# A change to a kernel

A Trainium2 kernel in raw Bass. Each change is traced through the code before it is run; then its result is given, and at the end why.

## The inputs

From the reference program:

~~~python
D_MODEL = 1024
BATCH = 1
SEQ = 1024
DEPTH = 2
DEC_BATCH = 8
DEC_SEQ = 16
PAST_LEN = 128
CHUNK = 64
N_HEADS = 16
HEAD_DIM = D_MODEL // N_HEADS
N_A_LAYERS = DEPTH // 2
N_B_LAYERS = DEPTH - N_A_LAYERS
BAND_CHUNKS = 8
BAND_PAST = BAND_CHUNKS * CHUNK
REL_CLIP = 128
N_REL = 2 * REL_CLIP + 1
D_FF = ((8 * D_MODEL // 3 + 255) // 256) * 256
Q_BLOCK = 128
EPS = 1e-6
NEG_INF = -1e30
kernel_name = "fox_yoco_chunkband_stream_step"
_drawn_inputs = setup_inputs
def setup_inputs(seed: int = 0) -> dict:
    key = jax.random.key(seed)
    ks = jax.random.split(key, 24)
    f32 = jnp.float32
    d_in = D_MODEL ** -0.5
    b_len = min(BAND_PAST, PAST_LEN)
    nrm = lambda k, shape, s: jax.random.normal(k, shape, f32) * s
    return {
        "x_prompt": nrm(ks[0], (BATCH, SEQ, D_MODEL), 1.0),
        "x_sample": nrm(ks[1], (DEC_BATCH, DEC_SEQ, D_MODEL), 1.0),
        "cache_a_k": nrm(ks[2], (N_A_LAYERS, DEC_BATCH, PAST_LEN, N_HEADS, HEAD_DIM), 1.0),
        "cache_a_v": nrm(ks[3], (N_A_LAYERS, DEC_BATCH, PAST_LEN, N_HEADS, HEAD_DIM), 1.0),
        "cache_a_logf": jax.nn.log_sigmoid(3.0 + nrm(ks[4], (N_A_LAYERS, DEC_BATCH, PAST_LEN, N_HEADS), 1.0)),
        "cache_b_k": nrm(ks[5], (DEC_BATCH, b_len, N_HEADS, HEAD_DIM), 1.0),
        "cache_b_v": nrm(ks[6], (DEC_BATCH, b_len, N_HEADS, HEAD_DIM), 1.0),
        "g_attn": 1.0 + nrm(ks[7], (DEPTH, D_MODEL), 0.02),
        "w_a_in": nrm(ks[8], (N_A_LAYERS, D_MODEL, 3 * D_MODEL + N_HEADS), d_in),
        "b_a_f": 3.0 + nrm(ks[9], (N_A_LAYERS, N_HEADS), 0.5),
        "w_a_out": nrm(ks[10], (N_A_LAYERS, D_MODEL, D_MODEL), d_in),
        "w_b_q": nrm(ks[11], (N_B_LAYERS, D_MODEL, D_MODEL), d_in),
        "rel_bias": nrm(ks[12], (N_B_LAYERS, N_HEADS, N_REL), 0.5),
        "w_b_out": nrm(ks[13], (N_B_LAYERS, D_MODEL, D_MODEL), d_in),
        "g_kv": 1.0 + nrm(ks[14], (D_MODEL,), 0.02),
        "w_kv": nrm(ks[15], (D_MODEL, 2 * D_MODEL), d_in),
        "g_ffn": 1.0 + nrm(ks[16], (DEPTH, D_MODEL), 0.02),
        "w_gate_up": nrm(ks[17], (DEPTH, D_MODEL, 2 * D_FF), d_in),
        "w_down": nrm(ks[18], (DEPTH, D_FF, D_MODEL), D_FF ** -0.5),
        "g_final": 1.0 + nrm(ks[19], (D_MODEL,), 0.02),
    }
def setup_inputs(seed=0):
    import zlib
    import numpy as np
    out = dict(_drawn_inputs(seed))
    spreads = {}
    factors = {'g_attn': 2.803, 'g_kv': 2.877, 'g_ffn': 2.837, 'g_final': 2.835}
    for name, (base, spread) in spreads.items():
        noise = np.random.default_rng([zlib.crc32(name.encode()), seed]).standard_normal(out[name].shape)
        drawn = base * np.exp(spread * noise) if base else spread * noise
        out[name] = __import__('jax').numpy.asarray(drawn.astype(out[name].dtype))
    for name, factor in factors.items():
        out[name] = (out[name] * factor).astype(out[name].dtype)
    return out
~~~

## The kernel

This version passes the check below. Parts that the changes do not touch are left out, as marked.

~~~python
from contextlib import ExitStack
import concourse.bass as bass
from concourse import mybir
F32 = mybir.dt.float32
F32R = mybir.dt.float32r
ALU = mybir.AluOpType
ACT = mybir.ActivationFunctionType
P = 128
D = 1024
KC = D // P
HEADS = 16
HD = 64
PAIRS = HEADS // 2
QT = 8
NT = QT + 1
TOK = NT * P
STREAMS = 8
NEW = 16
CACHED = 128
KT = QT + STREAMS + 1
DFF = 2816
# ... lines 22 to 27 stand in the diff
BIG = 3.0e38
SCALE = HD ** -0.5
BAND_TILES = 4
REL = 128
NREL = 2 * REL + 1
TOEP = (BAND_TILES + 1) * P + P
def f32(ap):
    return ap.bitcast(F32)
# ... lines 36 to 39 left out
class Phase:
    def __init__(self, nc, name):
        self.nc, self.name, self.ctx, self.sems = nc, name, ExitStack(), []
    def sem(self, what):
        self.sems.append(self.nc.alloc_semaphore(f"{self.name}_{what}"))
        return self.sems[-1]
    def sb(self, what, shape, dt=F32):
        return self.ctx.enter_context(self.nc.sbuf_tensor(f"{self.name}_{what}", shape, dt))
    def ps(self, what, shape):
        return self.ctx.enter_context(self.nc.psum_tensor(f"{self.name}_{what}", shape, F32))
    def __enter__(self):
        return self
    def __exit__(self, *e):
        if self.sems and not any(e):
# ... lines 54 to 63 stand in the diff
                pool.memset(ident[:], 0.0).then_inc(made, 1)
                pool.wait_ge(made, 2)
                pool.affine_select(out=ident[:], in_=ident[:], compare_op=ALU.not_equal, fill=1.0,
                                   base=0, pattern=[[-1, P]], channel_multiplier=1).then_inc(made, 1)
def stream_mask(pool, ms, made):
    pool.memset(ms[:], 0.0).then_inc(made, 1)
    n = 1
    for view, width in ((ms[:, 0:STREAMS * CACHED].rearrange("p (b k) -> p b k", b=STREAMS), CACHED),
                        (ms[:, STREAMS * CACHED:].rearrange("p (b k) -> p b k", b=STREAMS), NEW)):
        pool.wait_ge(made, n)
        pool.affine_select(out=view, in_=view, compare_op=ALU.is_ge, fill=NEG, base=0,
                           pattern=[[-NEW, STREAMS], [0, width]], channel_multiplier=1).then_inc(made, 1)
        pool.wait_ge(made, n + 1)
        pool.affine_select(out=view, in_=view, compare_op=ALU.is_ge, fill=NEG, base=NEW - 1,
                           pattern=[[NEW, STREAMS], [0, width]], channel_multiplier=-1).then_inc(made, 1)
# ... lines 79 to 99 stand in the diff
        if t:
            act.wait_ge(self.squared, t)
        act.activation(self.sq[:], self.h[:, t, :], ACT.Square,
                       accum_out=self.ss[:, t:t + 1]).then_inc(self.squared, 1)
    def rsqrt(self, pool, t):
        pool.wait_ge(self.squared, t + 1)
        pool.tensor_scalar(self.ms[:, t:t + 1], self.ss[:, t:t + 1], 1.0 / D, EPS,
                           ALU.mult, ALU.add).then_inc(self.mean_ready, 1)
        pool.wait_ge(self.mean_ready, t + 1)
# ... lines 109 to 121 stand in the diff
            pe.wait_ge(self.low_ready, 2 * t)
        for half in range(2):
            for j in range(4):
                c = 4 * half + j
# ... lines 126 to 130 left out
        src = self.ptr[:, half, :].rearrange("p (c n) -> p c n", c=4)
        return self.xh[:, 4 * half:4 * half + 4, cols], self.xl[:, 4 * half:4 * half + 4, cols], src
    def high(self, act, t):
        for half in range(2):
            xh, _, src = self.views(half, t)
            act.wait_ge(self.turned, 2 * t + half + 1)
            act.activation(xh, src, ACT.Copy).then_inc(self.high_ready, 1)
    def low(self, dve, t):
        for half in range(2):
            xh, xl, src = self.views(half, t)
            dve.wait_ge(self.high_ready, 2 * t + half + 1)
            dve.tensor_tensor(xl, src, f32(xh), ALU.subtract).then_inc(self.low_ready, 1)
    def ready(self, pe, t):
        pe.wait_ge(self.low_ready, 2 * t + 2)
class Turned:
    def __init__(self, ph, src, xh, xl):
        self.src, self.xh, self.xl = src, xh, xl
# ... lines 148 to 155 stand in the diff
        pass
    def scaled(self, dve, t):
        pass
    def turn(self, pe, t):
        pass
    def fetch(self, sp, t):
        if t >= 2:
            sp.wait_ge(self.low_ready, t - 1)
        sp.dma_start(self.raw[:, t % 2], self.src[:, t * P:(t + 1) * P].rearrange("(c p) n -> p c n", p=P)
                     ).then_inc(self.loaded[t % 2], 16)
    def high(self, act, t):
        act.wait_ge(self.loaded[t % 2], 16 * (t // 2 + 1))
        act.activation(self.xh[:, :, t * P:(t + 1) * P], self.raw[:, t % 2], ACT.Copy).then_inc(self.high_ready, 1)
    def low(self, dve, t):
        dve.wait_ge(self.high_ready, t + 1)
        dve.tensor_tensor(self.xl[:, :, t * P:(t + 1) * P], self.raw[:, t % 2],
# ... lines 172 to 177 stand in the diff
    return pe.matmul(out, xl, wh, start=False, stop=last)
# ... lines 179 to 186 stand in the diff
        stage = [0] * NS
        turned = [0] * NTS
# ... lines 189 to 198 left out
    def chunks_of(eng, body):
        before = {k: [0] * len(v) for k, v in dmas_of("add").items()}
        for n, kind in enumerate(kinds):
            per = dmas_of(kind)
            body(Chunk(n, kind, before))
            before = {k: [b + per[k][x] for x, b in enumerate(v)] for k, v in before.items()}
    storing = "add" not in kinds
    turning = "q" in kinds or "k" in kinds
    with Phase(nc, name) as ph:
        xh = ph.sb("xh", [P, KC, TOK], F32R)
        xl = ph.sb("xl", [P, KC, TOK], F32R)
        with Phase(nc, name + "w") as pw:
            wraw = pw.sb("raw", [P, KC, WC])
            wh = pw.sb("h", [P, KC, WC], F32R)
            wl = pw.sb("l", [P, KC, WC], F32R)
            acc = pw.ps("acc", [P, 3, WC])
            ptr = pw.ps("ptr", [P, 2, WC])
# ... lines 216 to 223 stand in the diff
                stage = pw.sb("stage", [P, NS, WC])
                stored = [pw.sem(f"stored{i}") for i in range(NS)]
            if turning:
# ... lines 227 to 229 left out
                t_done, th_done, tl_done = pw.sem("t_done"), pw.sem("th_done"), pw.sem("tl_done")
                t_stored = [pw.sem(f"t_stored{i}") for i in range(NTS)]
            if "k" in kinds:
                ct = pw.ps("ct", [P, WC])
                craw = pw.sb("craw", [P, NCS, WC])
                ch = pw.sb("ch", [P, NCS, WC])
                cl = pw.sb("cl", [P, NCS, WC])
# ... lines 237 to 256 stand in the diff
                rows = slice(t * P, (t + 1) * P)
                for c in range(KC):
                    if t == 0:
                        pe.wait_ge(wl_ready, KC * n + c + 1)
# ... lines 261 to 265 left out
            def empty(eng, ck, t):
                n = ck.n
                eng.wait_ge(acc_ready, NT * n + t + 1)
                if storing:
                    before = ck.before["stage"][t % NS]
# ... lines 271 to 274 left out
                    if turning:
                        before = ck.before["turns"][0]
# ... lines 277 to 336 left out
            def leftover(eng, turned_part):
                if kinds[-1] in ("q", "k"):
                    before = {k: [sum(dmas_of(x)[k][i] for x in kinds) for i in range(len(v))]
                              for k, v in dmas_of("add").items()}
                    turned_part(eng, Chunk(chunks, "v", before), -1)
            with nc.Block() as block:
                @block.sync
# ... lines 344 to 356 stand in the diff
                        for dst, s in turned_stores(kind, i, t, th[:, t % NTS, :], tl[:, t % NTS, :]):
                            sp.dma_start(dst, s).then_inc(t_stored[t % NTS], 16)
                    turns = cturns = 0
                    pending = None
                    for n, kind in enumerate(kinds):
                        i = seen.setdefault(kind, 0)
                        seen[kind] += 1
                        if n + 1 < chunks:
                            sp.wait_ge(wl_ready, KC * (n + 1))
# ... lines 366 to 369 left out
                        for t in range(NT):
# ... lines 371 to 378 left out
                            if kind == "k" and t:
# ... lines 380 to 384 left out
                                if u + NCS < STREAMS:
                                    sp.dma_start(craw[:, u % NCS, :], cached(i, u + NCS)).then_inc(c_loaded[u % NCS], 16)
                            if kind in ("q", "k"):
                                pending = (kind, i, t)
# ... lines 389 to 394 stand in the diff
                        for i in range(NS):
                            if totals["stage"][i]:
                                sp.wait_ge(stored[i], 16 * totals["stage"][i])
# ... lines 398 to 400 left out
                    if "k" in kinds:
                        for i in range(NCS):
                            sp.wait_ge(c_stored[i], 16 * totals["cached"][i])
                @block.gpsimd
                def _(pool):
                    for t in range(NT):
                        src.rsqrt(pool, t)
                @block.scalar
# ... lines 409 to 415 stand in the diff
                            if first:
                                src.high(act, t)
# ... lines 418 to 424 stand in the diff
                                    after_tile(act, ck, t - 1, turned_high, cached_high)
                                    empty(act, ck, t)
# ... lines 427 to 446 stand in the diff
                                if t:
# ... lines 448 to 455 left out
                def _(pe):
                    def chunk(ck):
                        first = ck.n == 0
                        for t in range(NT):
                            if first:
                                if t == 0:
                                    src.turn(pe, 0)
                                if t + 1 < NT:
                                    src.turn(pe, t + 1)
                                src.ready(pe, t)
                            multiply(pe, ck.n, t)
                            if first and storing:
                                if t:
                                    after_tile(pe, ck, t - 1, turn_tile, turn_cached)
                                if t == NT - 1:
                                    after_tile(pe, ck, t, turn_tile, turn_cached)
                            elif storing:
                                after_tile(pe, ck, t, turn_tile, turn_cached)
                    chunks_of(pe, chunk)
# ... lines 475 to 481 stand in the diff
        wl = ph.sb("wl", [P, KC, HEADS], F32R)
        bf = ph.sb("bf", [HEADS, 1])
        clf = ph.sb("clf", [P, STREAMS, HEADS])
# ... lines 485 to 495 left out
        loaded, split, made = ph.sem("loaded"), ph.sem("split"), ph.sem("made")
# ... lines 497 to 499 left out
        stored = ph.sem("stored")
        spans = [(0, WC), (WC, WC), (2 * WC, TOK - 2 * WC)]
        with nc.Block() as block:
            @block.sync
            def _(sp):
                with nc.allow_non_contiguous_dma("small"):
                    sp.dma_start(wraw[:], wf_ap.rearrange("(c p) n -> p c n", p=P)).then_inc(loaded, 16)
                    sp.dma_start(bf[:], bf_ap.rearrange("(h o) -> h o", o=1)).then_inc(loaded, 16)
                    sp.dma_start(clf[:], clf_ap.rearrange("b k h -> k b h")).then_inc(loaded, 16)
                    sp.wait_ge(lf_ready, 1)
                    sp.dma_start(lf_p.rearrange("(t p) h -> p t h", p=P), lf[:, 0:QT, :]).then_inc(stored, 16)
                    sp.dma_start(lf_s, lf[:, QT, :]).then_inc(stored, 16)
                    sp.wait_ge(chain, 7 + QT + 3)
                    sp.dma_start(negcum, ncum[:]).then_inc(stored, 16)
                    sp.wait_ge(stored, 48)
            @block.gpsimd
            def _(pool):
                pool.memset(tri[:], 1.0).then_inc(made, 1)
                pool.wait_ge(made, 1)
                pool.affine_select(out=tri[:], in_=tri[:], compare_op=ALU.is_ge, fill=0.0, base=0,
                                   pattern=[[1, P]], channel_multiplier=-1).then_inc(made, 1)
                pool.wait_ge(made, 2)
                pool.affine_select(out=trib[:].rearrange("p (b n) -> p b n", b=STREAMS),
                                   in_=tri[:].rearrange("p (b n) -> p b n", b=STREAMS),
                                   compare_op=ALU.is_ge, fill=0.0, base=0,
# ... lines 525 to 531 stand in the diff
                act.wait_ge(chain, 3)
                act.activation(w[:], w[:], ACT.Ln).then_inc(lnd, 1)
                act.wait_ge(turned, 1)
                act.activation(lf[:], pf[:, 0, 0:NT * HEADS].rearrange("p (t h) -> p t h", t=NT),
                               ACT.Copy).then_inc(lf_ready, 1)
                act.wait_ge(cq_turned, 1)
                act.activation(cq[:], pf[:, 1, 0:NT * HEADS].rearrange("p (t h) -> p t h", t=NT),
                               ACT.Copy).then_inc(cq_ready, 1)
            @block.vector
            def _(dve):
                steps = [0]
                def link(ins):
# ... lines 544 to 550 stand in the diff
                                       bf[:, 0:1], None, ALU.add))
                link(dve.scalar_tensor_tensor(u[:], z[:], -1.0, z[:], ALU.mult, ALU.max))
# ... lines 553 to 570 left out
                link(dve.tensor_tensor(cum[:, (KT - 1) * P:].rearrange("p (b n) -> p b n", b=STREAMS),
                                       pc[0:HEADS, 4, 0:P].rearrange("p (b n) -> p b n", b=STREAMS),
                                       past[:, :, CACHED - 1:CACHED].to_broadcast([HEADS, STREAMS, NEW]), ALU.add))
# ... lines 574 to 580 stand in the diff
                                       xh[:, c, at:at + width], xl[:, c, at:at + width], c == 0, c == KC - 1)
# ... lines 582 to 587 left out
                pe.wait_ge(made, 3)
# ... lines 589 to 602 left out
def attention_block(nc, name, ident, ks_d, qh_d, ql_d, v_parts, out_d, cq=None, negcum=None, toep=None):
# ... lines 604 to 651 left out
    with Phase(nc, name) as ph:
# ... lines 653 to 668 left out
        ms = ph.sb("mask", [P, wide])
# ... lines 670 to 739 left out
        with nc.Block() as block:
# ... lines 741 to 902 left out
                def low(p, first, step, part):
                    for n, pp in stage_units(p, first, step, part):
                        for r, cnt, g, hi, lo in splits(n, part):
                            dve.wait_ge(th_done, pp * R + r + 1)
                            dve.tensor_tensor(lo, tp[:, r % TB, 0:cnt * P].rearrange("p (k q) -> p k q", q=P),
                                              f32(hi), ALU.subtract).then_inc(tl_done, 1)
# ... lines 909 to 946 left out
            def _(pe):
# ... lines 948 to 995 left out
                def steps(p, rng, first):
# ... lines 997 to 1006 left out
                    assert scored is None
# ... lines 1008 to 1037 stand in the diff
        graw = ph.sb("graw", [P, KC, 2, GW])
        gh = ph.sb("gh", [P, KC, 2 * GW], F32R)
        gl = ph.sb("gl", [P, KC, 2 * GW], F32R)
# ... lines 1041 to 1044 left out
        ptr = ph.ps("ptr", [P, 2, WC])
        tps = ph.ps("tps", [P, WC])
        dn = ph.ps("dn", [P, 2, WC])
        gate = ph.sb("gate", [P, GW])
# ... lines 1049 to 1055 stand in the diff
        gu_ready, gate_ready, hid_ready = ph.sem("gu_ready"), ph.sem("gate_ready"), ph.sem("hid_ready")
        hid_turned, hidh_ready, hidl_ready = ph.sem("hid_turned"), ph.sem("hidh_ready"), ph.sem("hidl_ready")
        dn_ready, dn_used = ph.sem("dn_ready"), ph.sem("dn_used")
        wg_v = wgu.rearrange("(c p) (u n) -> p c u n", p=P, u=2)
        wd_v = wdn.rearrange("(c p) n -> p c n", p=P)
        DS = GC * D // WC
# ... lines 1062 to 1080 stand in the diff
            act.wait_ge(d_loaded, 16 * (g + 1))
            if not is_first(g):
                act.wait_ge(dn_ready, NT * g)
            for s in range(DS):
                act.activation(piece(dh, s), piece(draw, s), ACT.Copy).then_inc(dh_ready, 1)
# ... lines 1086 to 1146 left out
        def residual(dve, g, t):
            dve.wait_ge(dn_ready, NT * g + t + 1)
            dve.tensor_tensor(h[:, t, :], dn[:].rearrange("p a n -> p (a n)"), h[:, t, :],
                              ALU.add).then_inc(dn_used, 1)
        with nc.Block() as block:
            @block.sync
            def _(sp):
                def load_gu(g):
                    for u in range(2):
# ... lines 1156 to 1173 stand in the diff
                    if t == NT - 1 and more:
                        split_gu_high(act, g + 1)
# ... lines 1176 to 1189 left out
                with act.Fori(1, GROUPS - 1) as g:
                    for t in range(NT):
# ... lines 1192 to 1197 stand in the diff
                    if t == NT - 1 and more:
# ... lines 1199 to 1218 left out
                with dve.Fori(1, GROUPS - 1) as g:
                    for t in range(NT):
# ... lines 1221 to 1227 stand in the diff
                for t in range(NT):
                    if t + 1 < NT:
# ... lines 1230 to 1242 left out
                        turn(pe, g, t)
                with pe.Fori(1, GROUPS - 1) as g:
# ... lines 1245 to 1282 stand in the diff
        return ap.rearrange(pattern)
    x_p = a["x_prompt"][0]
    x_s = flat(a["x_sample"], "b t d -> (b t) d")
    y_p, y_s = y_p[0], flat(y_s, "b t d -> (b t) d")
# ... lines 1287 to 1298 left out
    at_d = scratch("attn_turned", (D, TOK))
    negcum = scratch("negcum", (HEADS, KT * P))
    line = scratch("distances", (HEADS, TOEP))
    toep = scratch("band_bias", (HEADS, P, TOEP - P)), scratch("stream_bias", (HEADS, P, CACHED + NEW))
    def weights(w, at=0):
        v = w.rearrange("(c p) n -> p c n", p=P)
        return lambda n: v[:, :, bass.ds(n * WC + at, WC)]
# ... lines 1306 to 1315 left out
        for dst, row, t, src in to:
# ... lines 1317 to 1345 left out
    with Phase(nc, "all") as al:
        h = al.sb("h", [P, NT, D])
        ident = al.sb("ident", [P, P])
        half = al.sb("half", [P, 1])
        cq = al.sb("cq", [P, NT, HEADS])
        x_in = [al.sem(f"x_in{t}") for t in range(NT)]
        kept = al.sem("kept")
        def load_x(sp, t0, t1):
            for t in range(t0, t1):
                sp.dma_start(h[:, t, :], x_p[t * P:(t + 1) * P, :] if t < QT else x_s).then_inc(x_in[t], 16)
# ... lines 1356 to 1384 stand in the diff
                sp.wait_ge(kept, 32)
OUTPUTS = [(1, 1024, 1024), (8, 16, 1024), (1, 1, 1024, 16, 64), (1, 1, 1024, 16, 64), (1, 1, 1024, 16),
# ... lines 1387 to 1405 left out
~~~

## The check

Each version is built for the chip and then run in the instruction-level simulator with its race detector on. The run must end, and the outputs must be finite and agree with the reference within bounds. A version can fail by a data race, a semaphore race, a deadlock, NaN or inf, wrong values, a read of memory that it has not written, or a refusal by the build. The simulator fills memory that was never written with NaN and refuses most reads of bytes that still belong to an earlier tile. The race detector takes semaphore waits and drains, with what follows from them, as order. Queue order serves between TensorE's matmuls and transposes, except in the row-tile case below; on another engine it does not order a compute instruction's write after an earlier compute instruction's read, whatever the distance. It also counts as data races, when nothing orders them, two engines on one PSUM bank and 32-partition quadrant, reads included; two matmuls from different row tiles of one tiling mode into one bank and quadrant; and two Pool instructions in which different Q7 cores both read or both write the same 16 partitions, the cores being counted from each operand's start partition. A wait on an engine's compute instruction covers its earlier compute instructions. Most reads of SBUF or PSUM bytes last written under another tensor's name are refused, padding included.

## Change 1, to the kernel above

~~~diff
--- before.py
+++ after.py
@@ -22,6 +22,7 @@
 GW = 256
 GROUPS = DFF // GW
 GC = GW // P
+PIECES = 4
 WC = 512
 EPS = 1e-6
 NEG = -1e30
@@ -54,10 +55,13 @@
             self.nc.clear_and_free_semaphores(self.sems)
             self.nc.all_engine_barrier()
         return self.ctx.__exit__(*e)
-def setup_block(nc, ident, half):
+def setup_block(nc, ident, half, load_gains):
     with Phase(nc, "setup") as ph:
         made = ph.sem("made")
         with nc.Block() as block:
+            @block.sync
+            def _(sp):
+                load_gains(sp)
             @block.gpsimd
             def _(pool):
                 pool.memset(half[:], -0.5).then_inc(made, 1)
@@ -79,21 +83,17 @@
         n += 2
     pool.wait_ge(made, n)
 class Norm:
-    def __init__(self, ph, h, g_ap, ident, half, xh, xl, ptr, x_in=None):
-        self.ph, self.h, self.g_ap, self.ident, self.half = ph, h, g_ap, ident, half
+    def __init__(self, ph, h, ident, half, xh, xl, ptr, x_in=None):
+        self.ph, self.h, self.ident, self.half = ph, h, ident, half
         self.xh, self.xl, self.ptr, self.x_in = xh, xl, ptr, x_in
-        self.g = ph.sb("g", [P, D])
         self.sq = ph.sb("sq", [P, D], mybir.dt.bfloat16)
         self.ss = ph.sb("ss", [P, NT])
         self.ms = ph.sb("ms", [P, NT])
         self.rs = ph.sb("rs", [P, NT])
         self.xn = ph.sb("xn", [P, 2, D])
-        self.g_loaded = ph.sem("g_loaded")
         self.squared, self.mean_ready, self.rs_ready = ph.sem("squared"), ph.sem("mean_ready"), ph.sem("rs_ready")
         self.xn_ready, self.turned = ph.sem("xn_ready"), ph.sem("turned")
         self.high_ready, self.low_ready = ph.sem("high_ready"), ph.sem("low_ready")
-    def load(self, sp):
-        sp.dma_start(self.g[:], self.g_ap.partition_broadcast(P)).then_inc(self.g_loaded, 16)
     def squares(self, act, t):
         if self.x_in:
             act.wait_ge(self.x_in[t], 16)
@@ -109,13 +109,11 @@
         pool.tensor_tensor(out=self.rs[:, t:t + 1], in0=self.ms[:, t:t + 1], in1=self.half[:],
                            op=ALU.pow).then_inc(self.rs_ready, 1)
     def scaled(self, dve, t):
-        if t == 0:
-            dve.wait_ge(self.g_loaded, 16)
         dve.wait_ge(self.rs_ready, t + 1)
         if t >= 2:
             dve.wait_ge(self.turned, 2 * (t - 1))
-        dve.scalar_tensor_tensor(self.xn[:, t % 2, :], self.h[:, t, :], self.rs[:, t:t + 1], self.g[:],
-                                 ALU.mult, ALU.mult).then_inc(self.xn_ready, 1)
+        dve.tensor_scalar(self.xn[:, t % 2, :], self.h[:, t, :], self.rs[:, t:t + 1], None,
+                          ALU.mult).then_inc(self.xn_ready, 1)
     def turn(self, pe, t):
         pe.wait_ge(self.xn_ready, t + 1)
         if t:
@@ -148,8 +146,6 @@
         self.raw = ph.sb("at", [P, 2, KC, P])
         self.loaded = [ph.sem(f"at_loaded{i}") for i in range(2)]
         self.high_ready, self.low_ready = ph.sem("high_ready"), ph.sem("low_ready")
-    def load(self, sp):
-        pass
     def squares(self, act, t):
         pass
     def rsqrt(self, pool, t):
@@ -172,6 +168,14 @@
                           f32(self.xh[:, :, t * P:(t + 1) * P]), ALU.subtract).then_inc(self.low_ready, 1)
     def ready(self, pe, t):
         pe.wait_ge(self.low_ready, t + 1)
+def split_high(act, high, raw, gain, c):
+    if gain is None:
+        return act.activation(high, raw, ACT.Copy)
+    return act.activation(high, raw, ACT.Copy, scale=gain[:, c:c + 1])
+def split_low(dve, low, raw, high, gain, c):
+    if gain is None:
+        return dve.tensor_tensor(low, raw, f32(high), ALU.subtract)
+    return dve.scalar_tensor_tensor(low, raw, gain[:, c:c + 1], f32(high), ALU.mult, ALU.subtract)
 def product(pe, out, xh, xl, wh, wl, first, last):
     pe.matmul(out, xh, wh, start=first, stop=False)
     pe.matmul(out, xh, wl, start=False, stop=False)
@@ -179,8 +183,9 @@
 class Chunk:
     def __init__(self, n, kind, before):
         self.n, self.kind, self.before = n, kind, before
-def dense_block(nc, name, h, ident, half, w_of, kinds, g_ap=None, turned_src=None, stage_stores=None,
-                turned_stores=None, cached=None, cached_stores=None, x_in=None, load_x=None, gate=None):
+def dense_block(nc, name, h, ident, half, w_of, kinds, gain_of=lambda n: None, turned_src=None,
+                stage_stores=None, turned_stores=None, cached=None, cached_stores=None, x_in=None, load_x=None,
+                gains_loaded=None, gate=None, aside=None):
     chunks = len(kinds)
     NS, NTS, NCS = 3, 3, 2
     def dmas_of(kind):
@@ -216,8 +221,9 @@
             if turned_src is not None:
                 src = Turned(pw, turned_src, xh, xl)
             else:
-                src = Norm(pw, h, g_ap, ident, half, xh, xl, ptr, x_in)
+                src = Norm(pw, h, ident, half, xh, xl, ptr, x_in)
             raw_loaded = pw.sem("raw_loaded")
+            piece_loaded = [pw.sem(f"piece_loaded{i}") for i in range(PIECES)]
             wh_ready, wl_ready, w_used = pw.sem("wh_ready"), pw.sem("wl_ready"), pw.sem("w_used")
             acc_ready, acc_used = pw.sem("acc_ready"), pw.sem("acc_used")
             if storing:
@@ -237,20 +243,24 @@
                 c_loaded = [pw.sem(f"c_loaded{i}") for i in range(NCS)]
                 c_done, ch_done, cl_done = pw.sem("c_done"), pw.sem("ch_done"), pw.sem("cl_done")
                 c_stored = [pw.sem(f"c_stored{i}") for i in range(NCS)]
-            def split_high(act, n):
-                act.wait_ge(raw_loaded, 16 * (n + 1))
+            def chunk_high(act, n):
+                if n:
+                    act.wait_ge(raw_loaded, 16 * n)
+                elif gains_loaded:
+                    act.wait_ge(*gains_loaded)
                 for c in range(KC):
                     if n:
                         if c < KC - 1:
                             act.wait_ge(w_used, (KC - 1) * (n - 1) + c + 1)
                         else:
                             act.wait_ge(acc_ready, NT * n)
-                    act.activation(wh[:, c, :], wraw[:, c, :], ACT.Copy).then_inc(wh_ready, 1)
-            def split_low(dve, n):
+                    elif c % (KC // PIECES) == 0:
+                        act.wait_ge(piece_loaded[c // (KC // PIECES)], 16)
+                    split_high(act, wh[:, c, :], wraw[:, c, :], gain_of(n), c).then_inc(wh_ready, 1)
+            def chunk_low(dve, n):
                 for c in range(KC):
                     dve.wait_ge(wh_ready, KC * n + c + 1)
-                    dve.tensor_tensor(wl[:, c, :], wraw[:, c, :], f32(wh[:, c, :]),
-                                      ALU.subtract).then_inc(wl_ready, 1)
+                    split_low(dve, wl[:, c, :], wraw[:, c, :], wh[:, c, :], gain_of(n), c).then_inc(wl_ready, 1)
             def multiply(pe, n, t):
                 if t >= 3 or n:
                     pe.wait_ge(acc_used, NT * n + t - 2)
@@ -344,13 +354,18 @@
                 def _(sp):
                     if load_x:
                         load_x(sp, 0, 2)
-                    src.load(sp)
-                    sp.dma_start(wraw[:], w_of(0)).then_inc(raw_loaded, 16)
+                    for i in range(PIECES):
+                        part = slice(i * KC // PIECES, (i + 1) * KC // PIECES)
+                        sp.dma_start(wraw[:, part, :], w_of(0)[:, part, :]).then_inc(piece_loaded[i], 16)
+                        if turned_src is not None and i == 0:
+                            src.fetch(sp, 0)
                     if load_x:
                         load_x(sp, 2, NT)
                     if turned_src is not None:
-                        for t in range(NT):
+                        for t in range(1, NT):
                             src.fetch(sp, t)
+                    if aside:
+                        aside.sync(sp)
                     seen = {}
                     def store_turned(kind, i, t, turns):
                         sp.wait_ge(tl_done, turns)
@@ -389,6 +404,8 @@
                     if pending:
                         turns += 1
                         store_turned(*pending, turns)
+                    if aside:
+                        aside.stored(sp)
                     totals = {k: [sum(dmas_of(x)[k][i] for x in kinds) for i in range(len(v))]
                               for k, v in dmas_of("add").items()}
                     if storing:
@@ -409,7 +426,7 @@
                 def _(act):
                     src.squares(act, 0)
                     src.squares(act, 1)
-                    split_high(act, 0)
+                    chunk_high(act, 0)
                     def chunk(ck):
                         first = ck.n == 0
                         for t in range(NT):
@@ -418,7 +435,7 @@
                                 if t + 2 < NT:
                                     src.squares(act, t + 2)
                             if t == NT - 1 and ck.n < chunks - 1:
-                                split_high(act, ck.n + 1)
+                                chunk_high(act, ck.n + 1)
                             if storing and not (first and t == 0):
                                 empty(act, ck, t - 1 if first else t)
                                 if first and t == NT - 1:
@@ -427,20 +444,27 @@
                                 after_tile(act, ck, t - 1 if first and t < NT - 1 else t, turned_high, cached_high)
                     chunks_of(act, chunk)
                     leftover(act, turned_high)
+                    if aside:
+                        aside.act(act)
                 @block.vector
                 def _(dve):
                     src.scaled(dve, 0)
                     src.scaled(dve, 1)
-                    split_low(dve, 0)
+                    chunk_low(dve, 0)
                     def chunk(ck):
                         first = ck.n == 0
                         for t in range(NT):
-                            if first:
+                            if first and storing:
                                 src.low(dve, t)
                                 if t + 2 < NT:
                                     src.scaled(dve, t + 2)
+                            elif first:
+                                if t == 0:
+                                    src.low(dve, 0)
+                                if t + 1 < NT:
+                                    src.low(dve, t + 1)
                             if t == NT - 1 and ck.n < chunks - 1:
-                                split_low(dve, ck.n + 1)
+                                chunk_low(dve, ck.n + 1)
                             if not storing:
                                 empty(dve, ck, t)
                             elif first:
@@ -475,7 +499,7 @@
                     leftover(pe, turn_tile)
         if gate:
             gate(xh, xl)
-def gate_block(nc, xh, xl, ident, wf_ap, bf_ap, clf_ap, lf_p, lf_s, negcum, cq):
+def gate_block(nc, xh, xl, ident, gain, wf_ap, bf_ap, clf_ap, lf_p, lf_s, negcum, cq):
     with Phase(nc, "gate") as ph:
         wraw = ph.sb("wraw", [P, KC, HEADS])
         wh = ph.sb("wh", [P, KC, HEADS], F32R)
@@ -525,7 +549,7 @@
                                    pattern=[[-NEW, STREAMS], [0, NEW]], channel_multiplier=1).then_inc(made, 1)
             @block.scalar
             def _(act):
-                act.wait_ge(loaded, 48)
+                act.wait_ge(split, 1)
                 act.activation(wh[:], wraw[:], ACT.Copy).then_inc(split, 1)
                 act.wait_ge(chain, 2)
                 act.activation(u[:], u[:], ACT.Exp, scale=-1.0).then_inc(lnd, 1)
@@ -544,7 +568,10 @@
                     steps[0] += 1
                     ins.then_inc(chain, 1)
                     dve.wait_ge(chain, steps[0])
-                dve.wait_ge(split, 1)
+                dve.wait_ge(loaded, 48)
+                dve.tensor_tensor(wraw[:], wraw[:], gain.rearrange("p (c o) -> p c o", o=1)
+                                  .to_broadcast([P, KC, HEADS]), ALU.mult).then_inc(split, 1)
+                dve.wait_ge(split, 2)
                 dve.tensor_tensor(wl[:], wraw[:], f32(wh[:]), ALU.subtract).then_inc(split, 1)
                 dve.wait_ge(f_ready, 1)
                 link(dve.tensor_scalar(z[:], pf[0:HEADS, :, :].rearrange("p a n -> p (a n)")[:, 0:TOK],
@@ -574,7 +601,7 @@
                 link(dve.tensor_scalar(ncum[:], cum[:], -1.0, None, ALU.mult))
             @block.tensor
             def _(pe):
-                pe.wait_ge(split, 2)
+                pe.wait_ge(split, 3)
                 for s, (at, width) in enumerate(spans):
                     for c in range(KC):
                         last = product(pe, pf[0:HEADS, s, 0:width], wh[:, c, :], wl[:, c, :],
@@ -1008,30 +1035,66 @@
                 pairs_loop(pe, steps)
 def slid(rows_ap, start, rows, cols):
     return bass.AP(tensor=rows_ap.tensor, offset=start, ap=[[rows_ap.shape[1], rows_ap.shape[0]], [-1, rows], [1, cols]])
-def distances_block(nc, rel_ap, line, toep):
-    with Phase(nc, "dist") as ph:
-        rb = ph.sb("rb", [HEADS, NREL])
-        row = ph.sb("row", [HEADS, TOEP])
-        loaded, made, stored = ph.sem("loaded"), ph.sem("made"), ph.sem("stored")
+class Distances:
+    def __init__(self, ph, rel_ap, line, toep):
+        self.rel_ap, self.line, self.toep = rel_ap, line, toep
+        self.rb = ph.sb("rb", [HEADS, NREL])
+        self.row = ph.sb("row", [HEADS, TOEP])
+        self.loaded, self.made = ph.sem("rel_loaded"), ph.sem("row_made")
+        self.line_stored, self.bias_stored = ph.sem("line_stored"), ph.sem("bias_stored")
+    def sync(self, sp):
+        sp.dma_start(self.rb[:], self.rel_ap).then_inc(self.loaded, 16)
+        sp.wait_ge(self.made, 2)
+        sp.dma_start(self.line, self.row[:]).then_inc(self.line_stored, 16)
+        sp.wait_ge(self.line_stored, 16)
+        sp.dma_start(self.toep[0], slid(self.line, P - 1, P, TOEP - P)).then_inc(self.bias_stored, 16)
+        for b in range(STREAMS):
+            sp.dma_start(self.toep[1][:, b * NEW:(b + 1) * NEW, :],
+                         slid(self.line, 4 * P - 1, NEW, CACHED + NEW)).then_inc(self.bias_stored, 16)
+    def act(self, act):
         far = TOEP - NREL
-        with nc.Block() as block:
-            @block.sync
-            def _(sp):
-                sp.dma_start(rb[:], rel_ap).then_inc(loaded, 16)
-                sp.wait_ge(made, 2)
-                sp.dma_start(line, row[:]).then_inc(stored, 16)
-                sp.wait_ge(stored, 16)
-                sp.dma_start(toep[0], slid(line, P - 1, P, TOEP - P)).then_inc(stored, 16)
-                for b in range(STREAMS):
-                    sp.dma_start(toep[1][:, b * NEW:(b + 1) * NEW, :],
-                                 slid(line, 4 * P - 1, NEW, CACHED + NEW)).then_inc(stored, 16)
-                sp.wait_ge(stored, 32 + 16 * STREAMS)
-            @block.vector
-            def _(dve):
-                dve.wait_ge(loaded, 16)
-                dve.tensor_copy(row[:, far:], rb[:, ::-1]).then_inc(made, 1)
-                dve.tensor_copy(row[:, 0:far], rb[:, NREL - 1:NREL].to_broadcast([HEADS, far])).then_inc(made, 1)
-def ffn_block(nc, name, h, ident, half, g_ap, wgu, wdn):
+        act.wait_ge(self.loaded, 16)
+        act.activation(self.row[:, far:], self.rb[:, ::-1], ACT.Copy).then_inc(self.made, 1)
+        act.activation(self.row[:, 0:far], self.rb[:, NREL - 1:NREL].to_broadcast([HEADS, far]), ACT.Copy
+                       ).then_inc(self.made, 1)
+    def stored(self, sp):
+        sp.wait_ge(self.bias_stored, 16 * (1 + STREAMS))
+class Final:
+    def __init__(self, ph, norm, h, g_ap, y_of):
+        self.h, self.g_ap, self.y_of, self.norm = h, g_ap, y_of, norm
+        self.g = ph.sb("g_final", [P, D])
+        self.g_loaded, self.y_ready = ph.sem("g_final_loaded"), ph.sem("y_ready")
+        self.stored = [ph.sem(f"y_stored{i}") for i in range(2)]
+    def load(self, sp):
+        sp.dma_start(self.g[:], self.g_ap.partition_broadcast(P)).then_inc(self.g_loaded, 16)
+    def squares(self, act, t, done, before):
+        act.wait_ge(done, before + t + 1)
+        act.wait_ge(self.norm.squared, NT + t)
+        act.activation(self.norm.sq[:], self.h[:, t, :], ACT.Square,
+                       accum_out=self.norm.ss[:, t:t + 1]).then_inc(self.norm.squared, 1)
+    def rsqrt(self, pool, t):
+        n = self.norm
+        pool.wait_ge(n.squared, NT + t + 1)
+        pool.tensor_scalar(n.ms[:, t:t + 1], n.ss[:, t:t + 1], 1.0 / D, EPS,
+                           ALU.mult, ALU.add).then_inc(n.mean_ready, 1)
+        pool.wait_ge(n.mean_ready, NT + t + 1)
+        pool.tensor_tensor(out=n.rs[:, t:t + 1], in0=n.ms[:, t:t + 1], in1=n.half[:],
+                           op=ALU.pow).then_inc(n.rs_ready, 1)
+    def scaled(self, dve, t):
+        if t == 0:
+            dve.wait_ge(self.g_loaded, 16)
+        dve.wait_ge(self.norm.rs_ready, NT + t + 1)
+        if t >= 2:
+            dve.wait_ge(self.stored[t % 2], 16 * (t // 2))
+        dve.scalar_tensor_tensor(self.norm.xn[:, t % 2, :], self.h[:, t, :], self.norm.rs[:, t:t + 1], self.g[:],
+                                 ALU.mult, ALU.mult).then_inc(self.y_ready, 1)
+    def store(self, sp, t):
+        sp.wait_ge(self.y_ready, t + 1)
+        sp.dma_start(self.y_of(t), self.norm.xn[:, t % 2, :]).then_inc(self.stored[t % 2], 16)
+    def all_stored(self, sp):
+        for i in range(2):
+            sp.wait_ge(self.stored[i], 16 * ((NT + 1 - i) // 2))
+def ffn_block(nc, name, h, ident, half, gain, wgu, wdn, final=None):
     with Phase(nc, name) as ph:
         xh = ph.sb("xh", [P, KC, TOK], F32R)
         xl = ph.sb("xl", [P, KC, TOK], F32R)
@@ -1049,7 +1112,9 @@
         hid = ph.sb("hid", [P, GW])
         hidh = ph.sb("hidh", [P, GC, P], F32R)
         hidl = ph.sb("hidl", [P, GC, P], F32R)
-        src = Norm(ph, h, g_ap, ident, half, xh, xl, ptr)
+        src = Norm(ph, h, ident, half, xh, xl, ptr)
+        end = Final(ph, src, h, *final) if final else None
+        piece_loaded = [ph.sem(f"piece_loaded{i}") for i in range(PIECES)]
         g_loaded, d_loaded = ph.sem("gu_loaded"), ph.sem("dn_loaded")
         gh_ready, gl_ready, g_used = ph.sem("gh_ready"), ph.sem("gl_ready"), ph.sem("g_used")
         dh_ready, dl_ready = ph.sem("dh_ready"), ph.sem("dl_ready")
@@ -1062,19 +1127,22 @@
         def is_first(g):
             return isinstance(g, int) and g == 0
         def split_gu_high(act, g):
-            act.wait_ge(g_loaded, 16 * 2 * (g + 1))
+            if not is_first(g):
+                act.wait_ge(g_loaded, 16 * 2 * g)
             for c in range(KC):
+                if is_first(g) and c % (KC // PIECES) == 0:
+                    act.wait_ge(piece_loaded[c // (KC // PIECES)], 32)
                 if not is_first(g):
                     if c < KC - 1:
                         act.wait_ge(g_used, (KC - 1) * (g - 1) + c + 1)
                     else:
                         act.wait_ge(gu_ready, NT * g)
-                act.activation(gh[:, c, :], graw[:, c].rearrange("p u n -> p (u n)"), ACT.Copy).then_inc(gh_ready, 1)
+                split_high(act, gh[:, c, :], graw[:, c].rearrange("p u n -> p (u n)"), gain, c).then_inc(gh_ready, 1)
         def split_gu_low(dve, g):
             for c in range(KC):
                 dve.wait_ge(gh_ready, KC * g + c + 1)
-                dve.tensor_tensor(gl[:, c, :], graw[:, c].rearrange("p u n -> p (u n)"), f32(gh[:, c, :]),
-                                  ALU.subtract).then_inc(gl_ready, 1)
+                split_low(dve, gl[:, c, :], graw[:, c].rearrange("p u n -> p (u n)"), gh[:, c, :],
+                          gain, c).then_inc(gl_ready, 1)
         def piece(buf, s):
             return buf[:, s // 2, (s % 2) * WC:(s % 2 + 1) * WC]
         def split_dn_high(act, g):
@@ -1156,18 +1224,29 @@
                         sp.dma_start(graw[:, :, u, :], wg_v[:, :, u, bass.ds(g * GW, GW)]).then_inc(g_loaded, 16)
                 def load_dn(g):
                     sp.dma_start(draw[:], wd_v[:, bass.ds(g * GC, GC), :]).then_inc(d_loaded, 16)
-                src.load(sp)
-                load_gu(0)
+                for i in range(PIECES):
+                    part = slice(i * KC // PIECES, (i + 1) * KC // PIECES)
+                    for u in range(2):
+                        sp.dma_start(graw[:, part, u, :], wg_v[:, part, u, 0:GW]).then_inc(piece_loaded[i], 16)
                 load_dn(0)
+                if end:
+                    end.load(sp)
                 with sp.Fori(1, GROUPS) as g:
                     sp.wait_ge(gl_ready, KC * g)
                     load_gu(g)
                     sp.wait_ge(dl_ready, DS * g)
                     load_dn(g)
+                if end:
+                    for t in range(NT):
+                        end.store(sp, t)
+                    end.all_stored(sp)
             @block.gpsimd
             def _(pool):
                 for t in range(NT):
                     src.rsqrt(pool, t)
+                if end:
+                    for t in range(NT):
+                        end.rsqrt(pool, t)
             @block.scalar
             def _(act):
                 def tile(g, t, more):
@@ -1192,6 +1271,10 @@
                         tile(g, t, True)
                 for t in range(NT):
                     tile(GROUPS - 1, t, False)
+                    if end and t:
+                        end.squares(act, t - 1, dn_used, NT * (GROUPS - 1))
+                if end:
+                    end.squares(act, NT - 1, dn_used, NT * (GROUPS - 1))
             @block.vector
             def _(dve):
                 def tile(g, t, more, first):
@@ -1221,7 +1304,12 @@
                         tile(g, t, True, False)
                 for t in range(NT):
                     tile(GROUPS - 1, t, False, False)
+                    if end and t > 1:
+                        end.scaled(dve, t - 2)
                 residual(dve, GROUPS - 1, NT - 1)
+                if end:
+                    for t in range(NT - 2, NT):
+                        end.scaled(dve, t)
             @block.tensor
             def _(pe):
                 src.turn(pe, 0)
@@ -1245,38 +1333,6 @@
                     group(g)
                 group(GROUPS - 1)
                 down(pe, GROUPS - 1, NT - 1)
-def final_block(nc, h, half, g_ap, y_of):
-    with Phase(nc, "final") as ph:
-        src = Norm(ph, h, g_ap, None, half, None, None, None)
-        y = ph.sb("y", [P, 3, D])
-        y_ready = ph.sem("y_ready")
-        stored = [ph.sem(f"stored{i}") for i in range(3)]
-        with nc.Block() as block:
-            @block.sync
-            def _(sp):
-                src.load(sp)
-                for t in range(NT):
-                    sp.wait_ge(y_ready, t + 1)
-                    sp.dma_start(y_of(t), y[:, t % 3, :]).then_inc(stored[t % 3], 16)
-                for i in range(3):
-                    sp.wait_ge(stored[i], 16 * (NT // 3))
-            @block.gpsimd
-            def _(pool):
-                for t in range(NT):
-                    src.rsqrt(pool, t)
-            @block.scalar
-            def _(act):
-                for t in range(NT):
-                    src.squares(act, t)
-            @block.vector
-            def _(dve):
-                dve.wait_ge(src.g_loaded, 16)
-                for t in range(NT):
-                    dve.wait_ge(src.rs_ready, t + 1)
-                    if t >= 3:
-                        dve.wait_ge(stored[t % 3], 16 * (t // 3))
-                    dve.scalar_tensor_tensor(y[:, t % 3, :], h[:, t, :], src.rs[:, t:t + 1], src.g[:],
-                                             ALU.mult, ALU.mult).then_inc(y_ready, 1)
 def build(nc, a, o):
     (y_p, y_s, ak_p, av_p, lf_p, bk_p, bv_p, ak_s, av_s, lf_s, bk_s, bv_s) = o
     def flat(ap, pattern):
@@ -1356,29 +1412,39 @@
             if t0:
                 for dst, src in ((bks, cbk), (bvs, cbv)):
                     sp.dma_start(dst[:, 0:CACHED - NEW, :], src[:, NEW:, :]).then_inc(kept, 16)
-        setup_block(nc, ident, half)
+        names = ("attn0", "ffn0", "kv", "attn1", "ffn1")
+        gains = al.sb("gains", [P, len(names), KC])
+        gain = {n: gains[:, i, :] for i, n in enumerate(names)}
+        gains_in = al.sem("gains_in")
+        def load_gains(sp):
+            with nc.allow_non_contiguous_dma("small"):
+                for n, src in zip(names, (a["g_attn"][0], a["g_ffn"][0], a["g_kv"], a["g_attn"][1], a["g_ffn"][1])):
+                    sp.dma_start(gain[n], src.rearrange("(c p) -> p c", p=P)).then_inc(gains_in, 16)
+        setup_block(nc, ident, half, load_gains)
         w_in = a["w_a_in"][0]
-        dense_block(nc, "qkv", h, ident, half, weights(w_in), "qqkkvv", g_ap=a["g_attn"][0],
+        w_qkv = weights(w_in)
+        dense_block(nc, "qkv", h, ident, half, lambda n: w_qkv((n + 4) % 6), "vvqqkk",
+                    gain_of=lambda n: gain["attn0"], gains_loaded=(gains_in, 16 * len(names)),
                     stage_stores=fox_stage, turned_stores=fox_turned,
                     cached=lambda i, b: cak[b, :, i * WC:(i + 1) * WC], cached_stores=cached_stores,
                     x_in=x_in, load_x=load_x,
-                    gate=lambda xh, xl: gate_block(nc, xh, xl, ident, w_in[:, 3 * D:], a["b_a_f"][0],
+                    gate=lambda xh, xl: gate_block(nc, xh, xl, ident, gain["attn0"], w_in[:, 3 * D:], a["b_a_f"][0],
                                                    a["cache_a_logf"][0], lfp, lfs, negcum, cq))
         attention_block(nc, "fox", ident, ks_d, qh_d, ql_d, parts(avp, cav, avs), at_d, cq=cq, negcum=negcum)
-        dense_block(nc, "aout", h, ident, half, weights(a["w_a_out"][0]), ("add", "add"), turned_src=at_d)
-        ffn_block(nc, "ffn0", h, ident, half, a["g_ffn"][0], a["w_gate_up"][0], a["w_down"][0])
-        w_kv = weights(a["w_kv"])
-        dense_block(nc, "kv", h, ident, half, lambda n: w_kv((n + 2) % 4), "vvkk", g_ap=a["g_kv"],
+        with Phase(nc, "dist") as dist:
+            dense_block(nc, "aout", h, ident, half, weights(a["w_a_out"][0]), ("add", "add"), turned_src=at_d,
+                        aside=Distances(dist, a["rel_bias"][0], line, toep))
+        ffn_block(nc, "ffn0", h, ident, half, gain["ffn0"], a["w_gate_up"][0], a["w_down"][0])
+        w_kv, w_q = weights(a["w_kv"]), weights(a["w_b_q"][0])
+        dense_block(nc, "band_in", h, ident, half, lambda n: w_kv((n + 2) % 4) if n < 4 else w_q(n - 4), "vvkkqq",
+                    gain_of=lambda n: gain["kv" if n < 4 else "attn1"],
                     stage_stores=band_stage, turned_stores=fox_turned,
                     cached=lambda i, b: cbk[b, :, i * WC:(i + 1) * WC], cached_stores=cached_stores)
-        dense_block(nc, "bq", h, ident, half, weights(a["w_b_q"][0]), "qq", g_ap=a["g_attn"][1],
-                    turned_stores=fox_turned)
-        distances_block(nc, a["rel_bias"][0], line, toep)
         attention_block(nc, "band", ident, ks_d, qh_d, ql_d, parts(vb_d[0:QT * P], cbv, vb_d[QT * P:]), at_d,
                         toep=toep)
         dense_block(nc, "bout", h, ident, half, weights(a["w_b_out"][0]), ("add", "add"), turned_src=at_d)
-        ffn_block(nc, "ffn1", h, ident, half, a["g_ffn"][1], a["w_gate_up"][1], a["w_down"][1])
-        final_block(nc, h, half, a["g_final"], lambda t: y_p[t * P:(t + 1) * P, :] if t < QT else y_s)
+        ffn_block(nc, "ffn1", h, ident, half, gain["ffn1"], a["w_gate_up"][1], a["w_down"][1],
+                  final=(a["g_final"], lambda t: y_p[t * P:(t + 1) * P, :] if t < QT else y_s))
         with nc.Block() as block:
             @block.sync
             def _(sp):
~~~

### Trace

1. Hunks in order.
   - `PIECES = 4` is added.
   - `setup_block` gains a sync body, `load_gains`.
   - `Norm` loses `g`, `g_loaded` and `load`; `scaled` becomes a `tensor_scalar` by `rs`.
   - `Turned.load` goes.
   - `split_high` and `split_low` are new, with a `[P,1]` gain.
   - `dense_block` gets `gain_of`, `gains_loaded`, `aside` and four `piece_loaded` semaphores; `raw_loaded` counts shift by 16.
   - Its sync body issues piece loads, fetches tile 0 early and calls `aside.sync`, later `aside.stored`; its scalar body ends with `aside.act`.
   - Its vector body runs `low` one tile ahead when not storing.
   - `gate_block` multiplies `wraw` by the gain, so `split` counts to 3.
   - `distances_block` becomes class `Distances`, its copies moved from DVE to ACT.
   - `Final` replaces `final_block` inside the last ffn, reusing `sq`, `ss`, `ms`, `rs`, `xn`.
   - ffn loads group 0 in pieces.
   - `build` orders qkv as "vvqqkk", fuses kv and bq as "vvkkqq", and wraps aout in Phase "dist".

2. Gains. Five DMAs add 16 each to `gains_in`, 80 in all, and `gains_loaded` is `(gains_in, 80)`. Is any read ahead of that? ACT waits for it in `chunk_high(act, 0)` before the first `split_high`. DVE reads `gain` only after `wh_ready`, which ACT raises. Gate and ffn come in later blocks. The layout "(c p) -> p c" matches the weight rows "(c p) n -> p c n", so `gain[:, c:c+1]` scales row c*128+p. The algebra holds, because x·rs·g·W equals (x·rs)·(gW). A `[128,1]` scale pointer is an ordinary ACTIVATE operand by the Trainium skill's ScalarE page, and the low part's pointer scalar is SBUF fp32.

3. Pieces. KC // PIECES is 2. Piece i covers c = 2i and 2i+1, and the waits stand at c = 0, 2, 4, 6 for 16 in `dense_block` and 32 in ffn (two DMAs each). These are full totals, which is what the DMA page asks for. For group g of ffn the wait is 32*g: g = 1 gives 32, the first `load_gu` in the Fori; g = 10 gives 320. The next load over `graw` follows `gl_ready` of 8*g. This closes.

4. `raw_loaded`. The loads of chunk 0 no longer touch it. Chunk n waits for 16*n: chunk 1 needs 16, and chunk 5 in qkv needs 80. The only place left that can supply it is the sync loop after `if n + 1 < chunks: sp.wait_ge(wl_ready, KC * (n + 1))`. The DMA line itself is left out, but the initial loads now name `piece_loaded`, so the first increment belongs to that loop.

5. Order of kinds. `w_qkv((n + 4) % 6)` gives 4, 5, 0, 1, 2, 3: v, v, q, q, k, k. band_in takes kv columns 2, 3, 0, 1, then q 0, 1. `leftover` runs for a last kind of k or q. NT is 9 and NTS is 3, so turned slots stay aligned over kind changes. The bodies that handle the transitions are left out and unchanged. No printed line contradicts the new order.

6. Gate. DVE waits for `loaded` 48, multiplies and makes `split` 1. ACT waits for 1, copies and makes it 2. DVE waits for 2, subtracts and makes it 3. PE waits for 3. Each increment follows the wait before it, and `chain` counts are untouched because the multiply is not linked. The 48 reaches ACT and PE through `split`.

7. `Distances` inside aout. Does the sync queue meet a wait that only a later part of another queue can meet?
   - SP order in aout: piece 0, `fetch(0)`, pieces 1 to 3, `fetch(1)` to `fetch(8)`, then `aside.sync(sp)`.
   - That call issues the `rb` load and then runs `sp.wait_ge(self.made, 2)`.
   - `made` is incremented only by the two activations in `Distances.act`.
   - ACT reaches them at `if aside: aside.act(act)`, behind `chunks_of(act, chunk)` and `leftover`.

8. Running ACT by hand with kinds ("add", "add"), chunks = 2. `chunk_high(act, 0)` passes on the pieces. In chunk 0, tiles 0 to 8 run `src.high`, fed by the fetches that SP has already issued; fetch 8 waits for `low_ready` 7, which DVE supplies. At t = 8, `if t == NT - 1 and ck.n < chunks - 1` holds (0 < 1), so `chunk_high(act, 1)` runs and its first line is `act.wait_ge(raw_loaded, 16)`. By step 4 that 16 comes from SP's kinds loop. The loop begins at `seen = {}` and below, behind `aside.sync(sp)`. SP stands at `made` 2 with `made` at 0, and ACT stands at `raw_loaded` 16 with it at 0.

9. Could another queue break the circle? PE multiplies chunk 0 and then needs `wl_ready` of chunk 1, which needs `wh_ready` from ACT. DVE waits for `wh_ready` in `chunk_low(dve, 1)`. Pool only runs `src.rsqrt`, a pass for `Turned`. None of them touches `made` or `raw_loaded`. The waits close a cycle on every schedule.

10. `Final`, briefly. ACT squares tile t after `dn_used` reaches 90+t+1. Pool counts run from NT+t+1. `xn` slot reuse waits for `stored[t % 2]` of 16*(t//2), and the totals are 5 and 4 stores, matching (10)//2 and (9)//2. `scaled` for t-2 comes after ACT's squares of t-2. There is no fault here, and it lies behind aout anyway.

11. Non-storing `low`: DVE runs `low(0)`, then `low(t + 1)`, each after `high_ready` t+2, which ACT gives without waiting on DVE. Fetch 2 needs `low_ready` 1, which comes. No cycle arises here.

12. Space. `rb` (1028 bytes) and `row` (3072 bytes) grow aout a little, and ffn trades `g` for `g_final`. Growth is small.

13. Weighing. Setup, qkv and fox show no fault in the printed lines. The first fault met is in aout: SP waits for `made` 2 ahead of the load of weight chunk 1, and ACT makes `row` only after using that chunk. It is certain on every schedule and precedes any output comparison. The forecast is a deadlock.

Verdict before the run: it deadlocks (chance of passing: 3 in 100).

### Result

The version deadlocked.

~~~text
DeadlockException: Deadlock detected!
simulate(): machine quiescent with 52 timeline(s) still parked — deadlock:
  core 0 I-5996: parked on SemWait { wait: SyncWait { sync_type: semaphore, id: 112, ant_name: Some("dist_row_made"), wait_mode: sem_ge_imm, wait_value: Some(2), wait_reg: None }, receive_overhead_ns: 0 }
  core 0 I-6045: parked on SemWait { wait: SyncWait { sync_type: semaphore, id: 119, ant_name: Some("aoutw_raw_loaded"), wait_mode: sem_ge_imm, wait_value: Some(16), wait_reg: None }, receive_overhead_ns: 4 }
  core 0 I-6117: parked on SemWait { wait: SyncWait { sync_type: semaphore, id: 124, ant_name: Some("aoutw_wh_ready"), wait_mode: sem_ge_imm, wait_value: Some(9), wait_reg: None }, receive_overhead_ns: 7 }
[cut]
~~~

## Trying a fix

Steps 7 and 8 found this. The parked waits are SP's for dist_row_made 2, ACT's for aoutw_raw_loaded 16 and DVE's for aoutw_wh_ready 9. The repair lets SP run its kinds loop before aside.sync, leaving aside.act in place.

~~~diff
--- before.py
+++ after.py
@@ -365,6 +365,4 @@
                         for t in range(1, NT):
                             src.fetch(sp, t)
-                    if aside:
-                        aside.sync(sp)
                     seen = {}
                     def store_turned(kind, i, t, turns):
@@ -406,4 +404,5 @@
                         store_turned(*pending, turns)
                     if aside:
+                        aside.sync(sp)
                         aside.stored(sp)
                     totals = {k: [sum(dmas_of(x)[k][i] for x in kinds) for i in range(len(v))]
~~~

SP now issues weight chunk 1, which needs only wl_ready 8, before it waits for made. ACT then finishes chunk_high(act, 1) and reaches aside.act, whose rb load SP issues without waiting on ACT's row. No count or allocation changes. The bias stores still end before aout does. What remains is a fault hidden in band_in's new k-to-q transition, whose lines are left out, or in Final; the printed counts there close, so a pass is likely. Chance of passing: 86 in 100.

The patched version passed the check.

The pass bears out the named cycle, though the patched version was not run on a chip. The patch cures it. It moves the `rb` load behind the load of weight chunk 1, and `aside.stored` now follows `aside.sync` directly. The forecast also rests on left-out lines of the kinds loop: the load of chunk 1 itself, and that nothing there makes SP wait for `aside.act` when the kind is "add". The pass agrees with both. The forecast's "needs only wl_ready 8" is short: on SP the load also stands behind `fetch(8)`, which waits for `low_ready` 7. No other printed place shows the slip.

## Why change 1 failed

The deciding rule is from the code: each queue meets its waits in program order, so a handshake between two queues must not stand ahead of work that the answering queue needs first. Before the change, `distances_block` was a block of its own, and DVE waited there only for `loaded`. A chip would hang too; the Trainium skill's page on debugging hangs lists unsatisfiable semaphore waits as a cause.

The trace in hindsight. The trace's forecast was right, and by the real cause. Steps 7 and 8 decided it; step 4 prepared it and step 9 excluded a way out. Step 11 is false in "which ACT gives without waiting on DVE": for t >= 2, `Turned.high` waits for the load of `fetch`, which waits for `low_ready` t - 1 from DVE. Its finding of no cycle there still holds, as `low(t + 1)` needs only the t lows that `fetch(t + 1)` asks for, and those come first. Step 4 inferred the left-out load line, and the parked wait of ACT agrees. Step 5 rested on left-out bodies. In step 12 the trade of `g` for `g_final` holds for ffn1 alone; ffn0 only drops `g`. The failing run settles neither the order of kinds nor `Final`; the pass of the patched version, which keeps both, shows them accepted by the check.

To carry over. When a separate block's work is folded into the queues of another block, follow each moved wait to the instruction that meets it, and check that the queue holding that instruction needs, up to that instruction, nothing that the waiting queue issues behind the wait.
